# A change to a kernel

A Trainium2 kernel in raw Bass. Each change is traced through the code before it is run; then its result is given, and at the end why.

## The inputs

From the reference program:

~~~python
D_MODEL = 1024
BATCH = 1
SEQ = 256
DEPTH = 1
GRID_W = 64
CTX_LEN = 256
HEAD_DIM = 64
ROPE_THETA = 10000.0
NORM_EPS = 1e-6
Q_BLOCK = 128
DIFF_HEADS = 4
DIFF_V_DIM = 2 * HEAD_DIM
DIFF_WIDTH = DIFF_HEADS * DIFF_V_DIM
GQA_Q_HEADS = 8
GQA_KV_HEADS = 2
GQA_GROUP = GQA_Q_HEADS // GQA_KV_HEADS
GQA_WIDTH = GQA_Q_HEADS * HEAD_DIM
MIX_WIDTH = DIFF_WIDTH + GQA_WIDTH
GQA_KV_WIDTH = GQA_KV_HEADS * HEAD_DIM
IN_COLS = 3 * DIFF_WIDTH + GQA_WIDTH + 2 * GQA_KV_WIDTH
_IN_SPLITS = (DIFF_WIDTH, 2 * DIFF_WIDTH, 3 * DIFF_WIDTH,
              3 * DIFF_WIDTH + GQA_WIDTH, 3 * DIFF_WIDTH + GQA_WIDTH + GQA_KV_WIDTH)
PEER_HEADS = 8
PEER_N_KEYS = 128
PEER_N_EXPERTS = PEER_N_KEYS * PEER_N_KEYS
PEER_QUERY_DIM = 256
PEER_HALF = PEER_QUERY_DIM // 2
PEER_TOPK = 16
PEER_CHUNK = 128
DEPTH_2 = 2
MIX_WIDTH_2 = D_MODEL
FOURIER_WIDTH = MIX_WIDTH_2 // 2
N_HEADS = (MIX_WIDTH_2 - FOURIER_WIDTH) // HEAD_DIM
N_KV_HEADS = 2
KV_GROUP = N_HEADS // N_KV_HEADS
BLOCK = 128
def setup_inputs(seed=0):
    out = dict(first_inputs(seed))
    for name, value in second_inputs(seed + 1).items():
        if name != "x":
            out[name + "_2"] = value
    return out
def setup_inputs(seed=0):
    import zlib
    import numpy as np
    out = dict(_drawn_inputs(seed))
    spreads = {}
    factors = {'norm1_g': 8.0,
     'norm2_g': 8.0,
     'diff_lq1': 8.0,
     'diff_lq2': 3.224,
     'diff_subln_g': 7.713,
     'gqa_q_norm_g': 8.0,
     'gqa_k_norm_g': 8.0,
     'peer_wq': 3.511,
     'peer_subkeys': 3.488,
     'peer_u': 3.946,
     'peer_v': 3.521,
     'norm1_2': 3.694,
     'b_fourier_2': 3.774,
     'q_norm_2': 8.0,
     'k_norm_2': 8.0,
     'sink_2': 8.0,
     'g_fourier_out_2': 6.167,
     'g_attn_out_2': 5.327,
     'norm2_2': 5.524,
     'conv_b_2': 5.462}
    for name, (base, spread) in spreads.items():
        noise = np.random.default_rng([zlib.crc32(name.encode()), seed]).standard_normal(out[name].shape)
        drawn = base * np.exp(spread * noise) if base else spread * noise
        out[name] = __import__('jax').numpy.asarray(drawn.astype(out[name].dtype))
    for name, factor in factors.items():
        out[name] = (out[name] * factor).astype(out[name].dtype)
    return out
~~~

## The kernel

This version passes the check below. Parts that the changes do not touch are left out, as marked.

~~~python
from contextlib import ExitStack
import numpy as np
import concourse.bass as bass
from concourse import mybir
F32 = mybir.dt.float32
F32R = mybir.dt.float32r
U32 = mybir.dt.uint32
ALU = mybir.AluOpType
ACT = mybir.ActivationFunctionType
AX = mybir.AxisListType
P = 128
D = 1024
S = 256
NC = S // P
KD = D // P
EPS = 1e-6
# ... lines 17 to 27 left out
FW = 512
HALF_S = S // 2 + 1
# ... lines 30 to 53 left out
PIECE = 1024
PIECES = 3
# ... lines 56 to 58 left out
PIECE_AT = [(j, q) for j, n in SPLIT if j < 5 for q in range(n)] + WO_AT \
    + [(j, q) for j, n in SPLIT if j > 6 for q in range(n)]
PL = len(PIECE_AT)
def slot_end(j):
    return max(p for p, (i, q) in enumerate(PIECE_AT) if i <= j) + 1
# ... lines 64 to 71 stand in the diff
NS = 16
GROUP = 4
# ... lines 74 to 76 left out
ENDS = tuple(GROUP * (g + 1) for g in range(GROUPS))
# ... lines 78 to 82 left out
    out, at = {}, 0
# ... lines 84 to 94 left out
IN_BANK = (4, 0, 2, 4, 0)
# ... lines 96 to 103 left out
class Chain:
    def __init__(self, eng, sem, passed):
        self.eng, self.sem, self.passed, self.base, self.n = eng, sem, passed, 0, 0
    def run(self, ins, settle=False):
        ins.then_inc(self.sem, 1)
        self.n += 1
        self.eng.wait_ge(self.sem, self.base + self.n)
        if settle:
            self.eng.sem_inc(self.passed, 1)
# ... lines 113 to 118 left out
def program(nc, x, ctx, const, lpar, b1w, wq, sk, uv, lw, out):
    with ExitStack() as stack:
        def sb(name, shape, dt=F32):
            return stack.enter_context(nc.sbuf_tensor(name, shape, dt))
        def sem(name):
            return stack.enter_context(nc.semaphore(name))
# ... lines 125 to 128 left out
        arena_r = sb("arena_r", [P, 82 * 256], F32R)
        hH = sb("hH", [P, KD, S], F32R)
# ... lines 131 to 133 left out
        xr = sb("xr", [P, NC, D])
# ... lines 135 to 144 left out
        ps = stack.enter_context(nc.psum_tensor("ps", [P, 8, 512], F32))
        def area(kb, *shape, of=arena):
            n = int(np.prod(shape))
            a = of[:, kb * 256:kb * 256 + n]
            if len(shape) == 2:
                return a.rearrange("p (a b) -> p a b", a=shape[0])
            if len(shape) == 3:
                return a.rearrange("p (a b c) -> p a b c", a=shape[0], b=shape[1])
            return a
# ... lines 154 to 156 left out
        def lpv(l, name):
            at, w = LO[name]
            return lps[:, l, at:at + w]
        ident = con("ident")
# ... lines 161 to 198 left out
        hrow = area(64, NC, D)
        diag = area(72, 4, P)
        qTs = area(74, 2, S)
        modrow_c = area(80, 512)
        skT = skb[:, :].rearrange("p (h n) -> p h n", n=NKEY)
# ... lines 204 to 210 stand in the diff
        qrow2 = area(17, NC, 512)
        krow2 = area(21, NC, 128)
# ... lines 213 to 225 left out
        hL = area(44, KD, S, of=arena_r)
        actH = area(0, FT, S, of=arena_r)
        actL = area(22, FT, S, of=arena_r)
        conv = area(52, 2, 2, S)
        sig = area(56, 2, S)
        wH = [area(58 + 8 * i, PIECE, of=arena_r) for i in range(PIECES)]
# ... lines 232 to 238 stand in the diff
        silu = small(8, 2)
        sil2 = small(8, 4)
# ... lines 241 to 243 left out
        ss = small(32)
        mean = small(32)
        inv = small(32)
        root = small(32)
        tmp = small(32)
        rstd = small(32)
# ... lines 250 to 284 left out
        sq_done, var_ready, root_done = sem("sq_done"), sem("var_ready"), sem("root_done")
# ... lines 286 to 307 left out
        diag_ready = sem("diag_ready")
        x_final = sem("x_final")
# ... lines 310 to 315 stand in the diff
        act_prod, act_hi = sem("act_prod"), sem("act_hi")
        l_sc, l_masked, l_mx, l_exp, l_pt, l_pto, l_pv, l_pvo = (sem(n) for n in (
            "l_sc", "l_masked", "l_mx", "l_exp", "l_pt", "l_pto", "l_pv", "l_pvo"))
        yt_done, yt_out = sem("yt_done"), sem("yt_out")
        l_yf, l_yfo, l_fo, l_oo, l_x = (sem(n) for n in ("l_yf", "l_yfo", "l_fo", "l_oo", "l_x"))
# ... lines 321 to 337 left out
        def transposes(pe, g0, tiles, off=0, base=0):
# ... lines 339 to 344 left out
        def leave(eng, ops, g0, parity, off=0, base=0):
# ... lines 346 to 372 left out
        def first_high(act, *pieces):
            for p in pieces:
                if p % 2 == 0:
                    wait_slot(act, p // 2)
                if p >= PIECES:
                    act.wait_ge(a_used, p - PIECES + 1)
                nc.scalar.activation(wHa[p % PIECES], first_raw(p), ACT.Copy).then_inc(a_hi, 1)
# ... lines 380 to 404 left out
        def in_high(act, *pieces):
            for p in pieces:
# ... lines 407 to 409 left out
                if p >= PIECES:
                    act.wait_ge(in_used, p - PIECES + 1)
                nc.scalar.activation(in_buffers(p)[0][p % PIECES], in_raw(p), ACT.Copy).then_inc(in_hi, 1)
        def in_rest(dve, *pieces):
            for p in pieces:
                dve.wait_ge(in_hi, p + 1)
                high, low = in_buffers(p)
# ... lines 417 to 427 left out
            return [[(AT[:, k, :], 0, DFT, None, None)] for k in range(4)]
# ... lines 429 to 441 stand in the diff
                act.wait_ge(l_half, 2)
            elif p < 2:
                act.wait_ge(piece_used, (l - 1) * PL + P_DOWN + 12)
            else:
                act.wait_ge(piece_used, l * PL + p - 2 - PIECES + 1)
        def weight_high(act, l, *pieces):
            for p in pieces:
                j, q = PIECE_AT[p]
                if l == 0 and p == 0:
                    act.wait_ge(first_in, 16)
                elif q == 0 or l == 0 and p == 2:
                    wait_lslot(act, l, j)
                buffers_free(act, l, p)
                if P_O <= p < P_UP:
                    for kk in range(2):
                        cols_, k = slice(kk * 512, (kk + 1) * 512), 2 * q + kk
                        last = nc.scalar.activation(high_of(l, p)[:, cols_], piece_raw(p)[:, cols_], ACT.Copy,
                                                    scale=lpv(l, "gmix")[:, k:k + 1])
                    last.then_inc(w_hi, 1)
                    continue
                nc.scalar.activation(high_of(l, p), piece_raw(p), ACT.Copy).then_inc(w_hi, 1)
        def weight_rest(dve, l, *pieces):
            for p in pieces:
                dve.wait_ge(w_hi, l * PL + p + 1)
                if P_O <= p < P_UP:
                    for kk in range(2):
                        cols_, k = slice(kk * 512, (kk + 1) * 512), 2 * PIECE_AT[p][1] + kk
                        last = nc.vector.scalar_tensor_tensor(low_of(l, p)[:, cols_], piece_raw(p)[:, cols_],
                                                              lpv(l, "gmix")[:, k:k + 1],
                                                              high_of(l, p)[:, cols_].bitcast(F32),
                                                              ALU.mult, ALU.subtract)
                    last.then_inc(w_lo, 1)
# ... lines 474 to 490 stand in the diff
        def mix_high(act, l, i):
            dst, src = mix_part(mixH, i)
            act.wait_ge(mix_tile, l * 4 + i + 1)
            nc.scalar.activation(dst, src, ACT.Copy).then_inc(mix_hi, 1)
        def mix_rest(dve, l, i):
            dst, src = mix_part(mixL, i)
            dve.wait_ge(mix_hi, l * 4 + i + 1)
            nc.vector.tensor_tensor(dst, src, mix_part(mixH, i)[0].bitcast(F32), ALU.subtract).then_inc(mix_lo, 1)
# ... lines 499 to 518 left out
        def heads_norm1(dve, V, run, variance, newton, rotate, cos1, sin1, rt, piece):
            dve.wait_ge(sq_done, 2)
# ... lines 521 to 542 left out
        def _(sp):
# ... lines 544 to 553 left out
            def l_used(l, j):
# ... lines 555 to 558 left out
                else:
                    sp.wait_ge(w_lo, l * PL + slot_end(j))
# ... lines 561 to 564 left out
            for n in range(B1_SLOTS):
# ... lines 566 to 569 left out
                if n == 1:
                    sp.dma_start(ctxr, ctx.rearrange("(c p) d -> p c d", p=P)).then_inc(ctx_in, 16)
                    sp.dma_start(xr[:, :, :], x.rearrange("(c p) d -> p c d", p=P)).then_inc(x_in, 16)
                if n == MOD_A + 1:
                    sp.dma_start(cst[:, head:CW], const[:, head:CW]).then_inc(const2_in, 16)
                    sp.dma_start(g1b, const[:, CW:CW + D]).then_inc(g1_in, 16)
# ... lines 576 to 600 left out
            for i in range(4):
                c, part = i % 2, slice((i // 2) * 512, (i // 2 + 1) * 512)
# ... lines 603 to 644 left out
        def _(pe):
# ... lines 646 to 707 left out
            for p, (b, q) in enumerate(IN_AT):
# ... lines 709 to 720 left out
                kp = PIECE // w
                whole_high, whole_low = in_buffers(p)
                for j in IN_CHUNKS[b]:
                    dst = ps[:, IN_BANK[b] + j, 0:w]
                    for kk in range(kp):
                        k, cols_ = q * kp + kk, slice(kk * w, (kk + 1) * w)
                        high, low = whole_high[p % PIECES][:, cols_], whole_low[p % PIECES][:, cols_]
# ... lines 728 to 940 left out
            for l in range(LAYERS):
# ... lines 942 to 948 left out
                    return last
# ... lines 950 to 966 stand in the diff
                        nc.tensor.matmul(dst, ah, high_of(l, p)[:, cols_], start=first, stop=False, skip_group_check=True)
                        nc.tensor.matmul(dst, ah, low_of(l, p)[:, cols_], start=False, stop=False, skip_group_check=True)
                        last = nc.tensor.matmul(dst, al, high_of(l, p)[:, cols_], start=False, stop=end,
                                                skip_group_check=True)
# ... lines 971 to 993 stand in the diff
                    if c == 0:
# ... lines 995 to 1007 left out
                def fourier(f):
                    if f < 2:
# ... lines 1010 to 1015 left out
                        for i in range(2):
                            part = ps[:, 5, i * HALF_S:(i + 1) * HALF_S]
# ... lines 1018 to 1049 left out
                def lvalues(m):
# ... lines 1051 to 1058 left out
                    last.then_inc(l_pv, 1)
# ... lines 1060 to 1068 left out
                def mix_tiles(i):
# ... lines 1070 to 1077 left out
                    for k in range(4):
                        at = half * 512 + k * P
                        last = nc.tensor.transpose(ps[:, bank, k * P:(k + 1) * P], mixr[:, c, at:at + P], ident)
                    last.then_inc(mix_tile, 1)
# ... lines 1082 to 1088 stand in the diff
                lscores(0)
                lscores(1)
                for m in range(8):
# ... lines 1092 to 1101 left out
                    else:
# ... lines 1103 to 1108 left out
                        mix_products(m - 4)
                    turned(m)
                    if m >= 1:
                        lvalues(m - 1)
                lvalues(7)
# ... lines 1114 to 1127 stand in the diff
                    for t in range(2):
                        p = P_UP + 2 * ft + t
                        pe.wait_ge(w_lo, l * PL + p + 1)
# ... lines 1131 to 1137 stand in the diff
                            last = nc.tensor.matmul(dst, low_of(l, p)[:, k * P:(k + 1) * P], hH[:, k, :], start=False,
                                                    stop=(k == KD - 1))
                        last.then_inc(piece_used, 1)
                pe.wait_ge(l_oo, 4 * l + 4)
# ... lines 1142 to 1154 left out
        def _(act):
            chain = Chain(act, act_step, passed)
# ... lines 1157 to 1159 left out
            def table(func):
                chain.run(nc.scalar.activation(unused, con("ident")[:, 0:1], func))
            def squares(rows, acc, j0, n=NC, waste=junk):
# ... lines 1163 to 1171 stand in the diff
                else:
                    act.wait_ge(mod_used, i + 1 - MOD_A - MOD_B)
# ... lines 1174 to 1177 left out
                nc.scalar.activation(mod_row(i), ps[0:4 if i < MOD_A else 2, bank, :], ACT.Copy).then_inc(modrow_out, 1)
# ... lines 1179 to 1183 left out
            act.sem_inc(sq_done, 1)
# ... lines 1185 to 1205 left out
            def rows_out(b, j):
                src = ps[:, IN_BANK[b] + j, :]
                if b == 0:
                    nc.scalar.activation(krow[:, j, 0:512], src, ACT.Copy).then_inc(proj_act, 1)
                elif b == 1:
                    nc.scalar.activation(gkraw[:, j, :], src[:, 0:128], ACT.Copy)
                    nc.scalar.activation(vrow[:, j, 512:640], src[:, 128:256], ACT.Copy).then_inc(proj_act, 1)
                elif b == 2:
                    nc.scalar.activation(gqraw[:, j - 2, :], src, ACT.Copy).then_inc(proj_act, 1)
                else:
                    nc.scalar.activation(vrow[:, j, 0:512], src, ACT.Copy).then_inc(proj_act, 1)
# ... lines 1217 to 1228 left out
            nc.scalar.activation(sqq, gqraw, ACT.Square).then_inc(sq_done, 1)
# ... lines 1230 to 1239 left out
            def heads_in(call, blocks, bank, gain=1.0):
                act.wait_ge(o_tile, call)
                nc.scalar.activation(oT[:, blocks[0]:blocks[-1] + 1, :], ps[:, bank, :].rearrange("p (k n) -> p k n", n=P),
                                     ACT.Copy, scale=gain).then_inc(o_out, 1)
            for m, (c, t) in enumerate(units()):
# ... lines 1245 to 1247 left out
                for s in range(2):
                    nc.scalar.activation(E[:, m % 2, s, :], ps[:, 2 * (m % 2) + s, :], ACT.Exp,
                                         bias=nmx[:, m % 2, s:s + 1], scale=HD ** -0.5,
                                         accum_out=zs[:, m % 2, s:s + 1]).then_inc(exp_done, 1)
# ... lines 1252 to 1255 left out
                if m == 8:
                    act.wait_ge(pv_out, 7)
                    nc.scalar.activation(head_sq[0], orow[:, 0, 0:512].rearrange("p (h d) -> p h d", d=P), ACT.Square)\
                        .then_inc(sq_done, 1)
# ... lines 1260 to 1270 left out
            nc.scalar.activation(head_sq[1], orow[:, 1, 0:512].rearrange("p (h d) -> p h d", d=P), ACT.Square)\
                .then_inc(sq_done, 1)
            heads_in(3, range(4, KD), 4)
            def norm2_in(c):
                act.wait_ge(n2_done, 2 * c + 1)
                for k in range(4):
                    nc.scalar.activation(hT[:, k, c * P:(c + 1) * P], ps[:, 0, k * P:(k + 1) * P], ACT.Identity,
                                         bias=modc[:, 24 + k, 0:1], scale=sc2[:, k:k + 1]).then_inc(n2_act, 1)
# ... lines 1279 to 1283 left out
            def queries_in(c, bank, done, out_done):
                act.wait_ge(done, 1)
                nc.scalar.activation(qTs[:, :, c * P:(c + 1) * P],
                                     ps[:, bank, 0:S].rearrange("p (s n) -> p s n", s=2), ACT.Copy).then_inc(out_done, 1)
# ... lines 1288 to 1304 left out
            def softmax(n, c):
                act.wait_ge(best_ready, n + 1)
                nc.scalar.activation(prob[:, c, :], best[:, c, :], ACT.Exp, bias=pz[:, c, 0:1],
                                     accum_out=pz[:, c, 1:2]).then_inc(prob_done, 1)
            def experts(n, c, ends=ENDS):
                for g, end in enumerate(ends):
                    start = ends[g - 1] if g else 0
                    act.wait_ge(dots_ready, TOPK * n + end)
                    part = slice(start, end)
                    nc.scalar.activation(gel[:, c, part], dots[:, c, part], ACT.Gelu).then_inc(gelu_done, 1)
# ... lines 1315 to 1335 left out
            def squares_of(c):
                act.wait_ge(wo_out, 6 + 2 * c)
                chain.run(nc.scalar.activation(sqx[:, c, :], xr[:, c, :], ACT.Square, accum_out=ss[:, c:c + 1]))
                act.sem_inc(sq_done, 1)
            squares_of(0)
            weight_high(act, 0, 0)
# ... lines 1342 to 1348 stand in the diff
                else:
                    weight_high(act, l, 2)
# ... lines 1351 to 1359 stand in the diff
                    if b == 1:
                        weight_high(act, l, 5, 6, 7)
                    for c in range(NC):
                        if b == 2 and c == 0:
                            act.wait_ge(l_u0, l + 1)
                        else:
                            act.wait_ge(piece_used, l * PL + slot_end(b))
                        src = ps[:, (4, 6, 0)[b] + c, :]
                        if b == 0:
                            nc.scalar.activation(qraw2[:, c, :], src, ACT.Copy, scale=rs1[:, c:c + 1]).then_inc(lproj_out, 1)
# ... lines 1370 to 1373 left out
                        else:
                            nc.scalar.activation(urow[:, c, :], src, ACT.Copy, scale=rs1[:, c:c + 1]).then_inc(lproj_out, 1)
                    if b == 1:
                        act.wait_ge(lproj_out, l * 6 + 4)
# ... lines 1378 to 1384 stand in the diff
                                                accum_out=ss[:, 2 * c + half:2 * c + half + 1])
                def waves_out(f):
# ... lines 1387 to 1400 left out
                for m in range(8):
# ... lines 1402 to 1415 left out
                    if m >= 2:
                        act.wait_ge(l_pv, l * 8 + m - 1)
                    nc.scalar.activation(PT2[:, m % 2, :], ps[:, 6 + m % 2, :], ACT.Copy).then_inc(l_pto, 1)
                    if m == 3:
                        mix_high(act, l, 0)
                    if m == 4:
                        chain.run(mix_square(0, 0))
                        chain.run(mix_square(1, 0))
                    if m >= 5:
# ... lines 1425 to 1443 stand in the diff
                    act.wait_ge(up_conv, l * 2 * FT + 2 * ft + 2)
# ... lines 1445 to 1447 left out
                def act_high(ft):
                    act.wait_ge(act_prod, l * FT + ft + 1)
                    nc.scalar.activation(actH[:, ft, :], sig[:, ft % 2, :], ACT.Copy).then_inc(act_hi, 1)
                for ft in range(FT):
                    for t in range(2):
                        p = P_UP + 2 * ft + t
                        act.wait_ge(piece_used, l * PL + p + 1)
# ... lines 1455 to 1468 left out
                if l + 1 < LAYERS:
                    weight_high(act, l + 1, 0, 1)
                    table(ACT.Sqrt)
        @block.vector
        def _(dve):
# ... lines 1474 to 1488 stand in the diff
                run(V.tensor_tensor(t[0][:, 0:w].rearrange("p (h d) -> p h d", d=HD),
                                    src.rearrange("p (h d) -> p h d", d=HD),
# ... lines 1491 to 1506 left out
            dve.sem_inc(pair_free, NS)
# ... lines 1508 to 1516 left out
            V.tensor_tensor(sil4[:, :, 2:4], sil2[:, :, 0:2], sil4[:, :, 0:2].bitcast(F32), ALU.subtract).then_inc(sil4_ready, 1)
            first_rest(dve, 0, 1, 2, 3)
            dve.wait_ge(sq_done, 1)
# ... lines 1520 to 1548 left out
            for k in range(KD):
# ... lines 1550 to 1561 left out
                V.tensor_tensor(hL1(k), hot, hH1[:, k, :].bitcast(F32), ALU.subtract).then_inc(n1_lo, 1)
# ... lines 1563 to 1572 left out
            def rotated(b, j, count):
                dst = krow[:, j, 0:512] if b == 0 else qrow[:, j - 2, 0:512]
                rotate(dst, ps[:, IN_BANK[b] + j, :], cos1[:, j - 2, :], sin1[:, j - 2, :], 8, 2, rt).then_inc(proj_dve, 1)
# ... lines 1576 to 1656 left out
            def gated(row, banks, call0):
                for i, (c, n, bank) in enumerate(banks):
                    dst = xr[:, c, n * 512:(n + 1) * 512]
# ... lines 1660 to 1689 left out
            def first_topk():
# ... lines 1691 to 1699 left out
                for half in range(2):
                    part, src = slice(8 * half, 8 * half + 8), repl if half else cand
# ... lines 1702 to 1739 left out
            def weights(n, c, g, ends):
                part = slice(ends[g - 1] if g else 0, ends[g])
# ... lines 1742 to 1744 left out
            def dot(n, c, k, at):
                dve.wait_ge(pair_in[at], 16 * n + 16)
                V.tensor_tensor_reduce(out=urows[at], in0=urows[at], in1=hrow[:, c, :], scale=1.0, scalar=0.0,
                                       op0=ALU.mult, op1=ALU.add, accum_out=dots[:, c, k:k + 1]).then_inc(dots_ready, 1)
            def products(n, c, ends=ENDS):
                for g, end in enumerate(ends):
                    start = ends[g - 1] if g else 0
                    for k in range(start, end):
                        dot(n, c, k, k)
                        if k == start and g > 0:
                            weights(n, c, g - 1, ends)
                    if g == 0:
                        dve.wait_ge(prob_done, n + 1)
                        run(V.reciprocal(pz[:, c, 2:3], pz[:, c, 1:2]))
                weights(n, c, len(ends) - 1, ends)
# ... lines 1760 to 1790 left out
            V.tensor_tensor(lpv(0, "n1"), lpv(0, "n1"), con("fgc"), ALU.mult).then_inc(l_par, 1)
# ... lines 1792 to 1799 left out
            for n in range(2):
                gated(g2b, [(1, n, 6 + n)], 6 + n)
                dve.sem_inc(l_half, 1)
# ... lines 1803 to 1805 left out
            for l in range(LAYERS):
                off = l * (L_TILES // 2)
                def statistics(call, *between):
                    square_of_chunk1()
                    dve.wait_ge(sq_done, call + 1)
                    variance(2, D)
                    weight_rest(dve, l, *between)
# ... lines 1813 to 1823 stand in the diff
                        dve.wait_ge(sq_done, 5 + c)
                        run(V.tensor_tensor_reduce(out=sqx[:, c, :], in0=sqx[:, c, :], in1=fg2[:, :], scale=1.0, scalar=0.0,
                                                   op0=ALU.mult, op1=ALU.add, accum_out=ss[:, 2 + c:3 + c]))
                    run(V.tensor_scalar(mean[:, 0:2], ss[:, 0:2], 1.0 / D, EPS, ALU.mult, ALU.add))
                    run(V.tensor_scalar(tmp[:, 0:2], ss[:, 2:4], 1.0 / D, None, ALU.mult))
                    run(V.scalar_tensor_tensor(mean[:, 2:4], mean[:, 0:2], EPS, tmp[:, 0:2], ALU.mult, ALU.add))
                    V.reciprocal(inv[:, 0:4], mean[:, 0:4]).then_inc(var_ready, 1)
                    weight_rest(dve, l, 3)
                    newton(4, 7)
# ... lines 1833 to 1839 stand in the diff
                def normed_residual(c):
                    run(V.scalar_tensor_tensor(xr[:, c, :], xr[:, c, :], pre[:, c:c + 1], con("fg"), ALU.mult, ALU.mult))
                weight_rest(dve, l, *range(5, P_O - 2))
                def rotation(i, gain):
# ... lines 1844 to 1851 left out
                def fold_fourier():
                    wait_lslot(dve, l, 4)
                    raw, folded = lslot(4)[:, 0:2048], lslot(4)[:, 2048:4096]
                    for t in range(2):
# ... lines 1856 to 1860 left out
                        else:
                            V.tensor_tensor(plus, near, far, ALU.add).then_inc(l_wf, 1)
                            V.tensor_tensor(minus, far, near, ALU.subtract).then_inc(l_wf, 1)
# ... lines 1864 to 1875 stand in the diff
                for c in range(NC):
                    own = slice(c * HD, (c + 1) * HD)
# ... lines 1878 to 1884 left out
                def lrows(m):
                    c, j = m // 4, m % 4
                    dve.wait_ge(l_pv, l * 8 + m + 1)
# ... lines 1888 to 1891 left out
                def fourier_rows(c):
                    dve.wait_ge(l_yf, 2 * l + c + 1)
                    V.tensor_tensor(mixr[:, c, 0:512], ps[:, 5, :], lpv(l, "bf"), ALU.add).then_inc(l_yfo, 1)
                sink = lpv(l, "sink").rearrange("p (j g) -> p j g", g=2)
                def lmax(m):
# ... lines 1897 to 1904 left out
                    dve.wait_ge(l_masked, l * 8 + m + 1)
                    run(V.tensor_reduce(nmx[:, m % 2, :], s3, AX.X, ALU.max))
# ... lines 1907 to 1913 stand in the diff
                for m in range(8):
                    dve.wait_ge(l_exp, l * 8 + m + 1)
# ... lines 1916 to 1933 left out
                    if m >= 5:
# ... lines 1935 to 1967 stand in the diff
                    dve.wait_ge(silu_done, l * FT + ft + 1)
                    V.tensor_tensor(sig[:, ft % 2, :], sig[:, ft % 2, :], conv[:, ft % 2, 1, :], ALU.mult)\
# ... lines 1970 to 1995 left out
                for n in range(2):
                    if n == 0:
                        dve.wait_ge(dn_half, l + 1)
                    else:
                        dve.wait_ge(piece_used, (l + 1) * PL)
                    for c in range(NC):
                        dst = xr[:, c, n * 512:(n + 1) * 512]
                        V.tensor_tensor(dst, dst, ps[:, 4 + 2 * n + c, :], ALU.add).then_inc(dn_out, 1)
                    dve.wait_ge(dn_out, 4 * l + 2 * n + 2)
                    dve.sem_inc(l_half, 1)
def table(n, d, theta, split):
    half = d // 2
    if split:
        freq = (np.float32(theta) ** (-np.arange(half, dtype=np.float32) / np.float32(half))).astype(np.float32)
        row, col = np.arange(n) // 64, np.arange(n) % 64
        ang = [row[:, None].astype(np.float32) * freq, col[:, None].astype(np.float32) * freq]
    else:
        freq = (np.float32(1) / np.float32(theta) ** (np.arange(0, d, 2, dtype=np.float32) / np.float32(d))).astype(np.float32)
        ang = [np.arange(n, dtype=np.float32)[:, None] * freq]
    cos = np.concatenate([np.concatenate([np.cos(a), np.cos(a)], 1) for a in ang], 1)
    sin = np.concatenate([np.concatenate([-np.sin(a), np.sin(a)], 1) for a in ang], 1)
    return cos.astype(np.float32), sin.astype(np.float32)
# ... lines 2018 to 2021 left out
def kernel(**inp):
# ... lines 2023 to 2036 left out
    def swap_heads(m, axis):
        shape = m.shape
        m = np.moveaxis(m, axis, 0)
        rest = m.shape[1:]
# ... lines 2041 to 2048 left out
    const = dict(
        ident=np.eye(P, dtype=np.float32),
# ... lines 2051 to 2080 left out
        half = FW // 2
# ... lines 2082 to 2108 left out
~~~

## The check

Each version is built for the chip and then run in the instruction-level simulator with its race detector on. The run must end, and the outputs must be finite and agree with the reference within bounds. A version can fail by a data race, a semaphore race, a deadlock, NaN or inf, wrong values, a read of memory that it has not written, or a refusal by the build. The simulator fills memory that was never written with NaN and refuses most reads of bytes that still belong to an earlier tile. The race detector takes semaphore waits and drains, with what follows from them, as order. Queue order serves between TensorE's matmuls and transposes, except in the row-tile case below; on another engine it does not order a compute instruction's write after an earlier compute instruction's read, whatever the distance. It also counts as data races, when nothing orders them, two engines on one PSUM bank and 32-partition quadrant, reads included; two matmuls from different row tiles of one tiling mode into one bank and quadrant; and two Pool instructions in which different Q7 cores both read or both write the same 16 partitions, the cores being counted from each operand's start partition. A wait on an engine's compute instruction covers its earlier compute instructions. Most reads of SBUF or PSUM bytes last written under another tensor's name are refused, padding included.

## Change 1, to the kernel above

~~~diff
--- before.py
+++ after.py
@@ -64,8 +64,8 @@
 P_O, P_UP, P_DOWN = slot_end(2), slot_end(6), slot_end(6 + UP)
 assert slot_end(5) == P_O + 6
 assert PL % PIECES == 0
-S_NORM1, S_NORM2 = 0, 8
-S_TILES = 16
+S_TILES = 8
+P_OWN = P_O + 7
 MIX_TILES = ((0, 0, 5), (0, 1, 3), (1, 0, 5), (1, 1, 5))
 MIX_BANK = ((2, 0), (6, 4))
 SCORE_BANK = (0, 2, 0, 2, 0, 2, 0, 0)
@@ -204,7 +204,7 @@
         g2b = wqb[:, 0:4, :].rearrange("p a b -> p (a b)")
         diag2 = wqb[:, 4:8, :].rearrange("p a b -> p (a b)").rearrange("p (a b) -> p a b", a=8)
         junk_h = hrow[:, 0, :]
-        scale_diag = area(16, NC, P)
+        scale_diag = area(8, NC, P)
         urow = area(8, NC, FW)
         qraw2 = area(12, NC, 512)
         kraw2 = area(16, NC, 128)
@@ -232,7 +232,9 @@
         wL = [area(62 + 8 * i, PIECE, of=arena_r) for i in range(PIECES)]
         first_wH = [area(kb, PIECE, of=arena_r) for kb in (0, 22)]
         first_wL = [area(kb, PIECE, of=arena_r) for kb in (4, 8)]
-        junk_l = area(23, 512)
+        junk_l = area(20, 512)
+        own_wH, own_wL = area(23, PIECE, of=arena_r), area(27, PIECE, of=arena_r)
+        junk_2 = [area(0, D), area(4, 512), area(6, 512)]
         junk_v = area(32, D)
         sqx = area(32, NC, D)
         junk = area(28, D)
@@ -310,6 +312,7 @@
         l_rows, lproj_out, l_qk = (sem(n) for n in ("l_rows", "lproj_out", "l_qk"))
         l_half, l_scale, dn_half, l_u0 = sem("l_half"), sem("l_scale"), sem("dn_half"), sem("l_u0")
         first_in, fg2_ready = sem("first_in"), sem("fg2_ready")
+        l2_tile, l2_hi, l2_lo, mix_first = sem("l2_tile"), sem("l2_hi"), sem("l2_lo"), sem("mix_first")
         w_hi, w_lo, piece_used = sem("w_hi"), sem("w_lo"), sem("piece_used")
         stile_done, hi_out, lo_out = sem("stile_done"), sem("hi_out"), sem("lo_out")
         mix_tile, mix_hi, mix_lo = sem("mix_tile"), sem("mix_hi"), sem("mix_lo")
@@ -429,13 +432,17 @@
         def piece_raw(p):
             j, q = PIECE_AT[p]
             return lslot(j)[:, q * PIECE:(q + 1) * PIECE]
+        def buffer_of(l, p):
+            return (l * (PL - 3) + p - 2 - (p > P_OWN)) % PIECES
         def high_of(l, p):
-            return first_wH[p] if p < 2 else wH[(l * (PL - 2) + p - 2) % PIECES]
+            return first_wH[p] if p < 2 else own_wH if p == P_OWN else wH[buffer_of(l, p)]
         def low_of(l, p):
-            return first_wL[p] if p < 2 else wL[(l * (PL - 2) + p - 2) % PIECES]
+            return first_wL[p] if p < 2 else own_wL if p == P_OWN else wL[buffer_of(l, p)]
         def buffers_free(act, l, p):
-            if p >= 2 + PIECES:
-                act.wait_ge(piece_used, l * PL + p - PIECES + 1)
+            if p == P_OWN:
+                act.wait_ge(l_pv, l * 8 + 8)
+            elif p >= 2 + PIECES:
+                act.wait_ge(piece_used, l * PL + p - PIECES + (0 if P_OWN < p <= P_OWN + PIECES else 1))
             elif l == 0 and p < 2:
                 act.wait_ge(pair_free, NS + TOPK * (STAGES - 1) + 12)
             elif l == 0:
@@ -474,17 +481,39 @@
                     continue
                 nc.vector.tensor_tensor(low_of(l, p), piece_raw(p), high_of(l, p).bitcast(F32), ALU.subtract)\
                     .then_inc(w_lo, 1)
-        def stile(g0, k):
-            return ps[:, (0, 1, 2, 3, 6, 7, 0, 1)[k] if g0 == S_NORM1 else k, 0:S]
-        def tiles_high(act, l, g0, dst, gain, tiles=range(KD)):
+        def stile(k):
+            return ps[:, (0, 1, 2, 3, 6, 7, 0, 1)[k], 0:S]
+        def tiles_high(act, l, dst, gain, tiles=range(KD)):
             for k in tiles:
-                act.wait_ge(stile_done, l * S_TILES + g0 + k + 1)
-                nc.scalar.activation(dst[:, k, :], stile(g0, k), ACT.Copy, scale=gain[:, k:k + 1]).then_inc(hi_out, 1)
-        def tiles_rest(dve, l, g0, dst, high, gain, tiles=range(KD)):
+                act.wait_ge(stile_done, l * S_TILES + k + 1)
+                nc.scalar.activation(dst[:, k, :], stile(k), ACT.Copy, scale=gain[:, k:k + 1]).then_inc(hi_out, 1)
+        def tiles_rest(dve, l, dst, high, gain, tiles=range(KD)):
             for k in tiles:
-                dve.wait_ge(hi_out, l * S_TILES + g0 + k + 1)
-                nc.vector.scalar_tensor_tensor(dst[:, k, :], stile(g0, k), gain[:, k:k + 1],
+                dve.wait_ge(hi_out, l * S_TILES + k + 1)
+                nc.vector.scalar_tensor_tensor(dst[:, k, :], stile(k), gain[:, k:k + 1],
                                                high[:, k, :].bitcast(F32), ALU.mult, ALU.subtract).then_inc(lo_out, 1)
+        def block_tile(c, k):
+            if c == 0:
+                return ps[:, (0, 2)[k // 4], (k % 4) * P:(k % 4 + 1) * P]
+            at = 0 if k < 4 else k % 2
+            return ps[:, (3, 1, 7, 6, 4, 4, 5, 5)[k], at * P:(at + 1) * P]
+        def block_full(c, k):
+            if c == 0:
+                return k // 4 + 1, 4 * (k // 4) + 4
+            return (k if k < 4 else 4 + (k - 4) // 2) + 3, KD + (k if k < 4 else k - k % 2 + 1) + 1
+        def block_high(act, l, c, tiles):
+            gain = lpv(l, "n2")
+            for k in tiles:
+                act.wait_ge(l2_tile, l * 8 + block_full(c, k)[0])
+                nc.scalar.activation(hH[:, k, c * P:(c + 1) * P], block_tile(c, k), ACT.Copy, scale=gain[:, k:k + 1])\
+                    .then_inc(l2_hi, 1)
+        def block_rest(dve, l, c, tiles):
+            gain = lpv(l, "n2")
+            for k in tiles:
+                dve.wait_ge(l2_hi, l * 2 * KD + block_full(c, k)[1])
+                nc.vector.scalar_tensor_tensor(hL[:, k, c * P:(c + 1) * P], block_tile(c, k), gain[:, k:k + 1],
+                                               hH[:, k, c * P:(c + 1) * P].bitcast(F32), ALU.mult, ALU.subtract)\
+                    .then_inc(l2_lo, 1)
         def mix_part(dst, i):
             half, c, bank = MIX_TILES[i]
             return dst[:, 4 * half:4 * half + 4, c * P:(c + 1) * P], ps[:, bank, :].rearrange("p (k n) -> p k n", k=4)
@@ -950,17 +979,17 @@
                 def raw_tiles(*tiles):
                     for k in tiles:
                         if k >= 6:
-                            pe.wait_ge(lo_out, l * S_TILES + S_NORM1 + k - 5)
+                            pe.wait_ge(lo_out, l * S_TILES + k - 5)
                         for c in range(NC):
-                            last = nc.tensor.transpose(stile(S_NORM1, k)[:, c * P:(c + 1) * P], xr[:, c, k * P:(k + 1) * P],
-                                                       ident)
+                            last = nc.tensor.transpose(stile(k)[:, c * P:(c + 1) * P], xr[:, c, k * P:(k + 1) * P], ident)
                         last.then_inc(stile_done, 1)
-                def scaled_tiles():
+                def scaled_tiles(c):
+                    pe.wait_ge(l_rows, 2 * l + c + 1)
                     for k in range(KD):
-                        for c in range(NC):
-                            last = nc.tensor.matmul(stile(S_NORM2, k)[:, c * P:(c + 1) * P], xr[:, c, k * P:(k + 1) * P],
-                                                    scale_diag[:, c, :], start=True, stop=True)
-                        last.then_inc(stile_done, 1)
+                        last = nc.tensor.matmul(block_tile(c, k), xr[:, c, k * P:(k + 1) * P], scale_diag[:, c, :],
+                                                start=True, stop=True)
+                        if k in ((0, 1, 2, 3, 5, 7) if c else (3, 7)):
+                            last.then_inc(l2_tile, 1)
                 def products(p, triples, close=True):
                     pe.wait_ge(w_lo, l * PL + p + 1)
                     for dst, ah, al, cols_, first, end in triples:
@@ -971,23 +1000,23 @@
                     if close:
                         last.then_inc(piece_used, 1)
                     return last
-                def rows_by(p0, w, banks, high, rest, g0=None, only=None):
+                def rows_by(p0, w, banks, high, rest, fresh=False, only=None):
                     kp = PIECE // w
                     for q in only or range(KD // kp):
-                        if g0 is not None:
-                            pe.wait_ge(lo_out, l * S_TILES + g0 + (q + 1) * kp)
+                        if fresh:
+                            pe.wait_ge(lo_out, l * S_TILES + (q + 1) * kp)
                         products(p0 + q, [
                             (ps[:, banks[c], 0:w], high[:, q * kp + kk, c * P:(c + 1) * P],
                              rest[:, q * kp + kk, c * P:(c + 1) * P], slice(kk * w, (kk + 1) * w),
                              q + kk == 0, q * kp + kk == KD - 1) for c in range(NC) for kk in range(kp)])
                 pe.wait_ge(l_half, 2 * l + 1)
                 raw_tiles(0, 1, 2, 3)
-                rows_by(0, 512, (4, 5), hH, hL, S_NORM1, (0,))
+                rows_by(0, 512, (4, 5), hH, hL, True, (0,))
                 pe.wait_ge(l_half, 2 * l + 2)
                 raw_tiles(4, 5, 6, 7)
-                rows_by(0, 512, (4, 5), hH, hL, S_NORM1, (1, 2, 3))
+                rows_by(0, 512, (4, 5), hH, hL, True, (1, 2, 3))
                 rows_by(4, 256, (6, 7), hH, hL)
-                rows_by(6, 512, (0, 1), hH, hL, None, (0, 1, 2))
+                rows_by(6, 512, (0, 1), hH, hL, False, (0, 1, 2))
                 for c in range(NC):
                     last = products(9, [(ps[:, c, :], hH[:, k, c * P:(c + 1) * P], hL[:, k, c * P:(c + 1) * P],
                                          slice((k - 6) * 512, (k - 5) * 512), False, k == KD - 1) for k in (6, 7)], c == 1)
@@ -1082,7 +1111,7 @@
                 def mix_products(i, chunks=range(NC)):
                     half, n, q = i // 4, (i // 2) % 2, i % 2
                     bank = MIX_BANK[half][n]
-                    products(P_O + i, [
+                    return products(P_O + i, [
                         (ps[:, bank + c, :], mixH[:, 4 * half + 2 * q + kk, c * P:(c + 1) * P],
                          mixL[:, 4 * half + 2 * q + kk, c * P:(c + 1) * P], slice(kk * 512, (kk + 1) * 512),
                          q + kk == 0, q + kk == 2) for c in chunks for kk in range(2)], chunks[-1] == NC - 1)
@@ -1114,14 +1143,14 @@
                 pe.wait_ge(mix_lo, l * 4 + 3)
                 mix_products(4, (0,))
                 mix_tiles(3)
-                mix_products(5, (0,))
+                mix_products(5, (0,)).then_inc(mix_first, 1)
+                mix_products(6, (0,))
+                mix_products(7, (0,)).then_inc(mix_first, 1)
                 pe.wait_ge(mix_lo, l * 4 + 4)
-                mix_products(4, (1,))
-                mix_products(5, (1,))
-                mix_products(6)
-                mix_products(7)
-                pe.wait_ge(l_rows, l + 1)
-                scaled_tiles()
+                for i in range(4, 8):
+                    mix_products(i, (1,))
+                scaled_tiles(0)
+                scaled_tiles(1)
                 for ft in range(FT):
                     if ft >= 2:
                         pe.wait_ge(up_conv, l * 2 * FT + 2 * (ft - 2) + 2)
@@ -1131,7 +1160,7 @@
                         dst = ps[:, 2 * (ft % 2) + t, 0:S]
                         for k in range(KD):
                             if ft == 0 and t == 0:
-                                pe.wait_ge(lo_out, l * S_TILES + S_NORM2 + k + 1)
+                                pe.wait_ge(l2_lo, l * 2 * KD + KD + k + 1)
                             high = high_of(l, p)[:, k * P:(k + 1) * P]
                             nc.tensor.matmul(dst, high, hH[:, k, :], start=(k == 0), stop=False)
                             nc.tensor.matmul(dst, high, hL[:, k, :], start=False, stop=False)
@@ -1163,9 +1192,9 @@
                 for j in range(n):
                     ins = nc.scalar.activation(waste, rows[:, j, :], ACT.Square, accum_out=acc[:, j0 + j:j0 + j + 1])
                     chain.run(ins)
-            def roots(n, call):
+            def roots(n, call, at=0):
                 act.wait_ge(var_ready, call)
-                nc.scalar.activation(root[:, 0:n], inv[:, 0:n], ACT.Sqrt).then_inc(root_done, 1)
+                nc.scalar.activation(root[:, at:at + n], inv[:, at:at + n], ACT.Sqrt).then_inc(root_done, 1)
             def mod_row_out(i, bank):
                 if i < MOD_A:
                     act.wait_ge(a_used, 2 * (i + 1))
@@ -1342,7 +1371,7 @@
             act.wait_ge(l_par, 1)
             for l in range(LAYERS):
                 off = l * (L_TILES // 2)
-                tiles_high(act, l, S_NORM1, hH, lpv(l, "n1"), range(4))
+                tiles_high(act, l, hH, lpv(l, "n1"), range(4))
                 if l == 0:
                     weight_high(act, l, 1, 2)
                     squares_of(1)
@@ -1351,9 +1380,9 @@
                     act.wait_ge(l_half, 2 * l + 2)
                     squares(xr, ss, 0, 1)
                     act.sem_inc(sq_done, 1)
-                tiles_high(act, l, S_NORM1, hH, lpv(l, "n1"), range(4, KD))
+                tiles_high(act, l, hH, lpv(l, "n1"), range(4, KD))
                 weight_high(act, l, 3)
-                roots(2 if l else 4, l * 4 + 7)
+                roots(2 if l else 4, l * 6 + 7)
                 weight_high(act, l, 4)
                 act.wait_ge(l_scale, l + 1)
                 for b in range(3):
@@ -1378,7 +1407,7 @@
                         nc.scalar.activation(sqk2, kraw2, ACT.Square)
                         nc.scalar.activation(sqq2, qraw2, ACT.Square).then_inc(sq_done, 1)
                         weight_high(act, l, 8, 9)
-                        roots(20, l * 4 + 8)
+                        roots(20, l * 6 + 8)
                         table(ACT.Exp)
                 def mix_square(c, half):
                     return nc.scalar.activation(junk_l, mixr[:, c, half * 512:(half + 1) * 512], ACT.Square,
@@ -1425,19 +1454,26 @@
                         weight_high(act, l, P_O + m - 2)
                     if m == 6:
                         mix_high(act, l, 2)
-                chain.run(mix_square(0, 1))
+                        mix_square(0, 1).then_inc(sq_done, 1)
+                table(ACT.Sqrt)
+                roots(2, l * 6 + 9)
                 weight_high(act, l, P_O + 6)
                 mix_high(act, l, 3)
+                weight_high(act, l, P_O + 7)
                 mix_square(1, 1).then_inc(sq_done, 1)
-                table(ACT.Sqrt)
-                roots(4, l * 4 + 9)
-                weight_high(act, l, *range(P_O + 7, P_UP + 2))
+                roots(2, l * 6 + 10, 2)
+                weight_high(act, l, P_UP)
+                act.wait_ge(l_oo, 4 * l + 2)
+                nc.scalar.activation(junk_2[0], xr[:, 0, :], ACT.Square, accum_out=ss[:, 4:5]).then_inc(sq_done, 1)
                 act.wait_ge(l_oo, 4 * l + 3)
-                squares(xr, ss, 0, 1)
-                act.sem_inc(sq_done, 1)
-                roots(2, l * 4 + 10)
+                nc.scalar.activation(junk_2[1], xr[:, 1, 0:512], ACT.Square, accum_out=ss[:, 6:7]).then_inc(sq_done, 1)
+                roots(1, l * 6 + 11, 4)
+                weight_high(act, l, P_UP + 1)
+                block_high(act, l, 0, range(4))
+                roots(1, l * 6 + 12, 5)
+                block_high(act, l, 0, range(4, KD))
+                block_high(act, l, 1, range(KD))
                 table(ACT.Silu)
-                tiles_high(act, l, S_NORM2, hH, lpv(l, "n2"))
                 weight_high(act, l, P_UP + 2)
                 cv = lpv(l, "conv").rearrange("p (f n) -> p f n", n=8)
                 def gate(ft):
@@ -1474,15 +1510,17 @@
             chain = Chain(dve, dve_step, passed)
             V = nc.vector
             run = chain.run
-            def variance(n, width):
-                run(V.tensor_scalar(mean[:, 0:n], ss[:, 0:n], 1.0 / width, EPS, ALU.mult, ALU.add))
-                V.reciprocal(inv[:, 0:n], mean[:, 0:n]).then_inc(var_ready, 1)
-            def newton(n, call):
+            def variance(n, width, at=0):
+                part = slice(at, at + n)
+                run(V.tensor_scalar(mean[:, part], ss[:, part], 1.0 / width, EPS, ALU.mult, ALU.add))
+                V.reciprocal(inv[:, part], mean[:, part]).then_inc(var_ready, 1)
+            def newton(n, call, at=0):
+                part = slice(at, at + n)
                 dve.wait_ge(root_done, call)
-                run(V.tensor_tensor(tmp[:, 0:n], root[:, 0:n], root[:, 0:n], ALU.mult))
-                run(V.tensor_tensor(tmp[:, 0:n], tmp[:, 0:n], mean[:, 0:n], ALU.mult))
-                run(V.tensor_scalar(tmp[:, 0:n], tmp[:, 0:n], -0.5, 1.5, ALU.mult, ALU.add))
-                run(V.tensor_tensor(rstd[:, 0:n], root[:, 0:n], tmp[:, 0:n], ALU.mult))
+                run(V.tensor_tensor(tmp[:, part], root[:, part], root[:, part], ALU.mult))
+                run(V.tensor_tensor(tmp[:, part], tmp[:, part], mean[:, part], ALU.mult))
+                run(V.tensor_scalar(tmp[:, part], tmp[:, part], -0.5, 1.5, ALU.mult, ALU.add))
+                run(V.tensor_tensor(rstd[:, part], root[:, part], tmp[:, part], ALU.mult))
             def rotate(dst, src, cos, sin, nh, parts, t):
                 half = HD // parts // 2
                 w = nh * HD
@@ -1813,11 +1851,11 @@
                     newton(2, call + 2)
                 if l == 0:
                     weight_rest(dve, l, 0)
-                tiles_rest(dve, l, S_NORM1, hL, hH, lpv(l, "n1"), range(4))
+                tiles_rest(dve, l, hL, hH, lpv(l, "n1"), range(4))
                 if l == 0:
                     weight_rest(dve, l, 1)
                 weight_rest(dve, l, 2)
-                tiles_rest(dve, l, S_NORM1, hL, hH, lpv(l, "n1"), range(4, KD))
+                tiles_rest(dve, l, hL, hH, lpv(l, "n1"), range(4, KD))
                 if l == 0:
                     dve.wait_ge(fg2_ready, 1)
                     for c in range(NC):
@@ -1833,7 +1871,7 @@
                     run(V.tensor_copy(pre, rstd[:, 0:2]))
                     run(V.tensor_copy(rs1, rstd[:, 2:4]))
                 else:
-                    statistics(l * 4 + 5, 3)
+                    statistics(l * 6 + 5, 3)
                     run(V.tensor_copy(rs1, rstd[:, 0:2]))
                 dve.sem_inc(l_scale, 1)
                 weight_rest(dve, l, 4)
@@ -1864,12 +1902,12 @@
                 rotation(0, lpv(l, "qn"))
                 rotation(1, lpv(l, "kn"))
                 fold_fourier()
-                dve.wait_ge(sq_done, l * 4 + 7)
+                dve.wait_ge(sq_done, l * 6 + 7)
                 run(V.tensor_reduce(ss[:, 0:16], sqq2.rearrange("p c (h d) -> p (c h) d", d=HD), AX.X, ALU.add))
                 run(V.tensor_reduce(ss[:, 16:20], sqk2.rearrange("p c (h d) -> p (c h) d", d=HD), AX.X, ALU.add))
                 variance(20, HD)
                 weight_rest(dve, l, P_O - 2, P_O - 1)
-                newton(20, l * 4 + 8)
+                newton(20, l * 6 + 8)
                 for raw, r0, nh in ((qraw2, 0, 16), (kraw2, 16, 4)):
                     r3 = raw.rearrange("p c (h d) -> p (c h) d", d=HD)
                     run(V.tensor_tensor(r3, r3, rstd[:, r0:r0 + nh].unsqueeze(2).broadcast_to([P, nh, HD]), ALU.mult))
@@ -1907,7 +1945,7 @@
                     run(V.tensor_tensor(nmx[:, m % 2, :], nmx[:, m % 2, :], sink[:, j, :], ALU.max))
                     V.tensor_scalar(nmx[:, m % 2, :], nmx[:, m % 2, :], -1.0, None, ALU.mult).then_inc(l_mx, 1)
                 if l == 0:
-                    dve.wait_ge(stile_done, S_NORM1 + KD)
+                    dve.wait_ge(stile_done, KD)
                     normed_residual(0)
                 lmax(0)
                 lmax(1)
@@ -1935,33 +1973,53 @@
                         weight_rest(dve, l, P_O + m - 2)
                     if m == 6:
                         mix_rest(dve, l, 2)
+                dve.wait_ge(sq_done, l * 6 + 8)
+                variance(2, FW)
                 lrows(7)
                 weight_rest(dve, l, P_O + 6)
                 mix_rest(dve, l, 3)
-                dve.wait_ge(sq_done, l * 4 + 8)
-                variance(4, FW)
-                newton(4, l * 4 + 9)
-                def mixed(half, n):
-                    dve.wait_ge(piece_used, l * PL + P_O + 4 * half + 2 * n + 2)
-                    for c in range(NC):
-                        dst, j = xr[:, c, n * 512:(n + 1) * 512], 2 * c + half
-                        V.scalar_tensor_tensor(dst, ps[:, MIX_BANK[half][n] + c, :], rstd[:, j:j + 1], dst, ALU.mult, ALU.add)\
-                            .then_inc(l_oo if half else l_fo, 1)
-                mixed(0, 0)
+                newton(2, l * 6 + 9)
+                def mixed(half, n, c):
+                    if half == 1 and c == 0:
+                        dve.wait_ge(mix_first, 2 * l + n + 1)
+                    else:
+                        dve.wait_ge(piece_used, l * PL + P_O + 4 * half + 2 * n + 2)
+                    if half == 1:
+                        dve.wait_ge(l_fo, 4 * l + 2 * c + 2)
+                    dst, j = xr[:, c, n * 512:(n + 1) * 512], 2 * c + half
+                    V.scalar_tensor_tensor(dst, ps[:, MIX_BANK[half][n] + c, :], rstd[:, j:j + 1], dst, ALU.mult, ALU.add)\
+                        .then_inc(l_oo if half else l_fo, 1)
+                def scale_rows(c, call, at):
+                    newton(1, call, at)
+                    V.tensor_scalar(scale_diag[:, c, :], ident, rstd[:, at:at + 1], None, ALU.mult).then_inc(l_rows, 1)
+                mixed(0, 0, 0)
+                mixed(0, 1, 0)
                 weight_rest(dve, l, P_O + 7)
-                mixed(0, 1)
-                dve.wait_ge(l_fo, 4 * l + 4)
-                mixed(1, 0)
-                mixed(1, 1)
+                mixed(1, 0, 0)
+                dve.wait_ge(sq_done, l * 6 + 9)
+                variance(2, FW, 2)
+                mixed(1, 1, 0)
+                newton(2, l * 6 + 10, 2)
+                mixed(0, 0, 1)
+                mixed(0, 1, 1)
+                dve.wait_ge(sq_done, l * 6 + 10)
+                variance(1, D, 4)
+                mixed(1, 0, 1)
+                scale_rows(0, l * 6 + 11, 4)
+                weight_rest(dve, l, P_UP)
+                dve.wait_ge(sq_done, l * 6 + 11)
+                run(V.tensor_scalar(mean[:, 6:7], ss[:, 6:7], 1.0 / D, EPS, ALU.mult, ALU.add))
+                mixed(1, 1, 1)
                 dve.wait_ge(l_oo, 4 * l + 4)
-                statistics(l * 4 + 8)
-                for c in range(NC):
-                    last = V.tensor_scalar(scale_diag[:, c, :], ident, rstd[:, c:c + 1], None, ALU.mult)
-                last.then_inc(l_rows, 1)
-                weight_rest(dve, l, P_UP)
-                tiles_rest(dve, l, S_NORM2, hL, hH, lpv(l, "n2"), range(4))
+                run(V.tensor_tensor_reduce(out=junk_2[2], in0=xr[:, 1, 512:1024], in1=xr[:, 1, 512:1024], scale=1.0,
+                                           scalar=0.0, op0=ALU.mult, op1=ALU.add, accum_out=ss[:, 7:8]))
+                run(V.scalar_tensor_tensor(mean[:, 5:6], ss[:, 7:8], 1.0 / D, mean[:, 6:7], ALU.mult, ALU.add))
+                V.reciprocal(inv[:, 5:6], mean[:, 5:6]).then_inc(var_ready, 1)
+                block_rest(dve, l, 0, range(2))
+                scale_rows(1, l * 6 + 12, 5)
+                block_rest(dve, l, 0, range(2, KD))
                 weight_rest(dve, l, P_UP + 1)
-                tiles_rest(dve, l, S_NORM2, hL, hH, lpv(l, "n2"), range(4, KD))
+                block_rest(dve, l, 1, range(KD))
                 weight_rest(dve, l, P_UP + 2)
                 cv = lpv(l, "conv").rearrange("p (f n) -> p f n", n=8)
                 def gated_value(ft):
~~~

### Trace

1. Inventory.
- Constants: `S_TILES` 16→8, new `P_OWN = P_O + 7`.
- Arena, in KB: `scale_diag` 16→8, `junk_l` 23→20, `own_wH` 23..27, `own_wL` 27..31, `junk_2` at 0..4, 4..6 and 6..8.
- Semaphores: `l2_tile`, `l2_hi`, `l2_lo`, `mix_first`.
- Weight buffers: `buffer_of`, `buffers_free`.
- Norm2 tiles are split by chunk: `block_tile`, `block_full`, `block_high`, `block_rest`, `scaled_tiles(c)`.
- PE: `rows_by` takes `fresh`, and the chunk 0 products of pieces 4..7 run early.
- `roots`, `variance` and `newton` take `at`. Counts per layer go from 4 to 6.
- ACT and DVE tails are reordered. `mixed` is per chunk.

2. Does the buffer rotation still match its waits? `PL % PIECES == 0`, so layer 1 also gives (p-2-(p>P_OWN))%3. For p=P_OWN+1 the index is (p-3)%3. The previous holder is p-4=P_O+4, index (p-6)%3, the same. The wait is `piece_used` ≥ l*PL+p-3, meaning pieces through p-4. For P_OWN+3 the holder is P_OWN-1, again p-4. For P_OWN+4 the holder is P_OWN+1=p-3, and the wait has +1. Layer 1, p=2: buffer 0, last held by PL-3 with index (PL-6)%3=0, and the unchanged wait is (l*PL)-2, covering PL-3. Rotation and waits agree.

3. Are the sq_done counts right? Layer 0: `squares_of` gives 5 and 6, sqq2 7, mix (0,1) 8, mix (1,1) 9, xr chunk 0 10, xr half chunk 11. DVE waits 7, 8, 9, 10, 11. Layer 1: `statistics(l*6+5)` waits 12, then 13 to 17. var_ready in layer 0: 7, 8, then 9 (cols 0:2), 10 (2:4), 11 (col 4), 12 (the bare reciprocal on col 5). ACT roots: 7, 8, 9, 10, 11, 12. Layer 1 starts at 13, and `newton(2, call + 2)` is 13. These counts meet.

4. Do the statistic columns match? `mix_square(c, half)` fills column 2c+half. At m==4, columns 0 and 2; at m==6, column 1; finally column 3. `variance(2, FW)` reads 0:2, `variance(2, FW, 2)` reads 2:4. `mixed` uses j=2c+half. For chunk 1 norm2, mean[6]=ss6/D+EPS and mean[5]=ss7/D+mean[6]: the sum of both halves with EPS once. The run calls separate these dependent instructions. Values stand.

5. Is `mix_square(0,1)` without chain.run a same-engine race with `mix_square(1,1)` on `junk_l`? `table(ACT.Sqrt)` follows through chain.run, whose wait on a later ACT instruction covers the earlier one. It reads mixr chunk 0 half 1, which `mix_high(act, l, 2)` has already reached through mix_tile. Ordered.

6. Does the early PE work deadlock? PE waits mix_lo 3, runs 4(c0), mix_tiles(3), then 5, 6, 7 for c0. Products 7 needs w_lo P_O+8. ACT: roots 9 (DVE computes variance before lrows(7)), weight_high P_O+6 (piece P_O+3 used), mix_high(3) (mix_tile 4, issued before product 5), weight_high P_OWN (l_pv 8). DVE: weight_rest P_O+6, mix_rest 3, newton 9, mixed(0,*,0), weight_rest P_O+7. Neither waits for a product after mix_tiles(3), so PE moves and the cycle does not form.

7. Continue. DVE mixed(1,0,0) needs mix_first 1, set on product 5's c0. sq_done 9 comes from ACT after weight_high P_OWN. mixed(1,1,0) needs mix_first 2. ACT roots 10, then weight_high P_UP needs P_O+5 used: product 4(c1), after mix_lo 4, already given. l_oo 2 gives sq 10; mixed(1,0,1) needs P_O+6 used and gives l_oo 3. ACT gives sq 11, roots 11. scale_rows(0) gives l_rows 1; PE fills c0 tiles; ACT block_high(0, 0..3) gives l2_hi 4. DVE block_rest(0, range(2)) needs exactly 4. var_ready 12 precedes it, so roots 12 proceeds, then scale_rows(1). It runs through.

8. xr order: `mixed(1,n,c)` reads what mixed(0,n,c) wrote. It waits `l_fo` ≥ 4l+2c+2. l_fo rises (0,0,0),(0,1,0),(0,0,1),(0,1,1): 2 for c=0, 4 for c=1. l_oo 2 means all of chunk 0; 3 adds chunk 1's first half; DVE waits 4 before squaring the second half. PE's l_rows waits cover the DVE writes.

9. PSUM. scaled_tiles(0) fills banks 0 and 2, whose readers mixed(0,1,0) and mixed(0,0,0) precede l_rows 1. scaled_tiles(1) fills 3,1,7,6,4,5; mixed reads of those all precede l_rows 2. l2_tile: c=0 counts 1,2 after k=3,7; c=1 counts 3,4,5,6,7,8 after k=0,1,2,3,5,7. `block_full` gives 3..6, then 7 and 8. DVE waits l2_hi KD+k+1 for single banks, KD+6 for k=4,5 and KD+8 for k=6,7, so ACT has left each bank first. For c=0, ACT on bank 2 runs beside DVE on bank 0, different banks.

10. Does the first up product collide? Its bank 0 waits l2_lo ≥ 16l+9 at k=0, after all c0 rests. Bank 1 (t=1) comes after every k wait. Banks 2, 3 come later still. During mixing, chunk 1 products write 7 and 5 while DVE reads 6 and 4. mix_tiles(3) uses bank 5; product 6(c0) uses bank 4, and mix_lo 4 precedes bank 5's overwrite. The bank × quadrant rule in the Trainium skill's PSUM page is kept.

11. Arena. `own_*` overlaps actL (22..44), but actL is written after silu_done, behind P_UP products that follow piece 7 on PE. junk_2 and scale_diag overlap actH tiles 0..8, written after scaled tiles. `junk_l` covers the tail of qrow2 (17..21) and all of krow2 (21..22), whose transposes should precede the score loop. Occupants of 0..8 and 23..31 during attention and the homes of mixH, mixL lie in left-out lines 213 to 225; the l_pv 8 wait covers PE attention reads. No printed line conflicts.

12. Operands: VectorE `tensor_tensor_reduce` has both inputs in SBUF, from the same partitions. Each `scalar_tensor_tensor` takes at most one PSUM tensor. ACT Square, Copy and Sqrt are used after the Sqrt load, with Silu loaded afterwards. `products` returns `last`, and chunk 0 calls carry only mix_first, so that matmul has one increment.

13. Weighing: counts, banks, buffers and waits close. The riskiest new access is ACT's write of `own_wH` at 23..27, closed for PE readers by `act.wait_ge(l_pv, l * 8 + 8)`. Remaining risk is an unseen arena occupant, which could appear as a race or as a refused read. The forecast is a pass.

Verdict before the run: it passes the check (chance of passing: 80 in 100).

### Result

The version passed the check. It also gave the right result on a Trainium2 chip.

## Why change 1 passed

A near version failed with a data race:

~~~text
PsumBankConflict: PSUM bank conflict (core 0): DVE READ(ps) and the earlier Activation READ(ps) both use PSUM bank 0, partitions 0-31, and nothing orders them: the earlier instruction is Activation instruction #652 and engine DVE is only synchronized with Activation instructions through #649.
Prior Instruction I-7212 : ACT Activation wait:S[l2_tile]>=1 out=[dt.float32r@hH_set+768:[[2048, 128], [1, 128]]] in=[dt.float32@ps_set+384:[[4096, 128], [1, 128]], 0, dt.float32@lps_set+11:[[1696, 128], [1, 1]], 0] func=ActivationFunctionType.Copy  update:S[l2_hi]++1
[cut]
~~~

From that version to this one:

~~~diff
--- before.py
+++ after.py
@@ -496,9 +496,14 @@
             if c == 0:
                 return ps[:, (0, 2)[k // 4], (k % 4) * P:(k % 4 + 1) * P]
-            return ps[:, (3, 1, 7, 6)[k // 2], (k % 2) * P:(k % 2 + 1) * P]
+            at = 0 if k < 4 else k % 2
+            return ps[:, (3, 1, 7, 6, 4, 4, 5, 5)[k], at * P:(at + 1) * P]
+        def block_full(c, k):
+            if c == 0:
+                return k // 4 + 1, 4 * (k // 4) + 4
+            return (k if k < 4 else 4 + (k - 4) // 2) + 3, KD + (k if k < 4 else k - k % 2 + 1) + 1
         def block_high(act, l, c, tiles):
             gain = lpv(l, "n2")
             for k in tiles:
-                act.wait_ge(l2_tile, l * 6 + (2 + k // 2 if c else k // 4) + 1)
+                act.wait_ge(l2_tile, l * 8 + block_full(c, k)[0])
                 nc.scalar.activation(hH[:, k, c * P:(c + 1) * P], block_tile(c, k), ACT.Copy, scale=gain[:, k:k + 1])\
                     .then_inc(l2_hi, 1)
@@ -506,5 +511,5 @@
             gain = lpv(l, "n2")
             for k in tiles:
-                dve.wait_ge(l2_hi, l * 2 * KD + c * KD + k + 1)
+                dve.wait_ge(l2_hi, l * 2 * KD + block_full(c, k)[1])
                 nc.vector.scalar_tensor_tensor(hL[:, k, c * P:(c + 1) * P], block_tile(c, k), gain[:, k:k + 1],
                                                hH[:, k, c * P:(c + 1) * P].bitcast(F32), ALU.mult, ALU.subtract)\
@@ -984,5 +989,5 @@
                         last = nc.tensor.matmul(block_tile(c, k), xr[:, c, k * P:(k + 1) * P], scale_diag[:, c, :],
                                                 start=True, stop=True)
-                        if k % 4 == 3 or c == 1 and k % 2 == 1:
+                        if k in ((0, 1, 2, 3, 5, 7) if c else (3, 7)):
                             last.then_inc(l2_tile, 1)
                 def products(p, triples, close=True):
~~~

The easiest place to break is where Activation and DVE both read the transposed norm2 tiles in PSUM. `block_high` and `block_rest` read the same tiles, and several tiles share a bank. The message names a DVE read of `ps` in bank 0 beside Activation #652, while DVE is synchronized only through #649. The printed Activation reads `ps_set+384`, tile k=3 of chunk 0, so #649 is likely k=0: the near version waited only `l * 2 * KD + c * KD + k + 1`, which is 1 at k=0, with k=1, 2, 3 of bank 0 still to be read.

This version waits `block_full(c, k)[1]`: 4 for k=0..3 and 8 for k=4..7 of chunk 0. For chunk 1 the first four tiles have banks 3, 1, 7, 6 to themselves and wait 9, 10, 11, 12. The pairs in banks 4 and 5 wait 14 and 16. Each value covers Activation's last tile in that bank. The `l2_tile` waits (1, 2, then 3 to 8) do the same for PE's writes.

The message states the bank and quadrant rule with reads included. The Trainium skill's PSUM page also says a ScalarE read with a VectorE read collides on the chip. The near version on a chip: not run.

The trace in hindsight. The forecast was right. Step 9 decided it: "DVE waits l2_hi KD+k+1 for single banks, KD+6 for k=4,5 and KD+8 for k=6,7" recounts to 9..12, 14 and 16. For chunk 0 it gave only "ACT on bank 2 runs beside DVE on bank 0"; the waits of 4 and 8 are the reason, and step 7 quotes the 4.

Step 5 holds: it says "which `mix_high(act, l, 2)` has already reached through mix_tile", and `MIX_TILES[2]` is `(1, 0, 5)`, the same chunk 0, half 1. No false number was found in the steps.

Step 11 left the occupants of 0..8 and 23..31 open, and guessed that the transposes of `qrow2` and `krow2` come early; the pass settles these for the simulator only.

To carry over. When Activation and DVE both read tiles packed into one PSUM bank, check that DVE's wait covers Activation's last tile in that bank and quadrant, not only the tile DVE is about to read.
